# A change to a kernel

A Trainium2 kernel in raw Bass. Each change is traced through the code before it is run; then its result is given, and at the end why.

## The inputs

From the reference program:

~~~python
D_MODEL = 1024
BATCH = 1
SEQ = 256
DEPTH = 1
HEAD_DIM = 64
W_BR = D_MODEL // 2
N_BRANCH = 3
H_A = W_BR // HEAD_DIM
MOBA_BLOCK = 256
MOBA_TOPK = 3
MOBA_QCHUNK = 32
DIL_PAIRS = ((128, 1), (512, 4), (2048, 16))
N_DIL = len(DIL_PAIRS)
H_B = W_BR // HEAD_DIM
DIL_QCHUNK = 64
H_C = W_BR // HEAD_DIM
KV_C = 2
SWA_WINDOW = 128
N_BUCKETS = 32
REL_MAX_DIST = 2048
H_TOT = H_A + N_DIL * H_B + H_C
OFF_A = 0
OFF_B = H_A
OFF_C = H_A + N_DIL * H_B
EPS = 1e-6
NEG_INF = -1e30
SPLIT_SIZES = ([W_BR] * 4
               + [N_DIL * W_BR] * 3 + [W_BR]
               + [W_BR, KV_C * HEAD_DIM, KV_C * HEAD_DIM, W_BR]
               + [N_BRANCH * D_MODEL])
C_IN = int(sum(SPLIT_SIZES))
SPLIT_POINTS = [int(v) for v in np.cumsum(SPLIT_SIZES)[:-1]]
D_MIX = D_MODEL
ATTN_HEADS = (D_MIX // 2) // HEAD_DIM
ATTN_DIM = ATTN_HEADS * HEAD_DIM
CONV_DIM = D_MIX - ATTN_DIM
CONV_K = 3
IDX_HEADS = 8
IDX_DIM = 64
IDX_SCALE = (IDX_DIM ** -0.5) * (IDX_HEADS ** -0.5)
def setup_inputs(seed=0):
    out = dict(first_inputs(seed))
    for name, value in second_inputs(seed + 1).items():
        if name != "x":
            out[name + "_2"] = value
    return out
def setup_inputs(seed=0):
    import zlib
    import numpy as np
    out = dict(_drawn_inputs(seed))
    spreads = {}
    factors = {'ln_g': 3.984,
     'qk_g': 5.259,
     'sinks': 56.136,
     'norm1_g_2': 8.825,
     'q_norm_g_2': 64.0,
     'k_norm_g_2': 64.0,
     'kidx_norm_g_2': 48.888,
     'norm2_g_2': 8.0,
     'w_router_2': 3.931,
     'router_bias_2': 8.0,
     'w1_2': 3.971,
     'w3_2': 3.718,
     'w2_2': 3.7,
     'ws1_2': 3.541,
     'ws3_2': 3.36,
     'ws2_2': 3.353}
    for name, (base, spread) in spreads.items():
        noise = np.random.default_rng([zlib.crc32(name.encode()), seed]).standard_normal(out[name].shape)
        drawn = base * np.exp(spread * noise) if base else spread * noise
        out[name] = __import__('jax').numpy.asarray(drawn.astype(out[name].dtype))
    for name, factor in factors.items():
        out[name] = (out[name] * factor).astype(out[name].dtype)
    return out
~~~

## The kernel

This version passes the check below. Parts that the changes do not touch are left out, as marked.

~~~python
import math
import numpy as np
import concourse.bass as bass
from concourse import mybir
from contextlib import ExitStack
F32 = mybir.dt.float32
F32R = mybir.dt.float32r
I32 = mybir.dt.int32
ALU = mybir.AluOpType
ACT = mybir.ActivationFunctionType
AX = mybir.AxisListType
P = 128
TOK = 256
NT = TOK // P
DM = 1024
KT = DM // P
HD = 64
W_BR = 512
WK = W_BR // P
# ... lines 20 to 22 left out
N_EXP = 64
ED = 256
FT = ED // P
TOP_KEYS = 64
TOPK_STEPS = 1 + 2 * TOP_KEYS // 8 + 2
SCALE = HD ** -0.5
# ... lines 29 to 31 left out
NREL_PAD = 384
CH = 512
N_ADA = 6 * DM // CH
C_ID, C_CAUS, C_FREQ, C_TRI, C_IOTA, C_THR_ROW = 0, 128, 384, 392, 520, 648
C_COL, C_EXP, C_THR, C_N = 776, 777, 778, 779
# ... lines 37 to 71 left out
        for hf in range(2):
# ... lines 73 to 79 left out
    for it in steps:
        if it[0] in SPLIT_OF and (SPLIT_OF[it[0]], it[1]) not in jobs:
            jobs.append((SPLIT_OF[it[0]], it[1]))
    s = []
    for it in steps:
# ... lines 85 to 89 left out
        if it[0] not in SPLIT_OF and it[0] != "branch":
            continue
        nxt = None
        last_gate = it[0] == "proj" and CHUNKS[it[1]][0] == "gate" and CHUNKS[it[1]][3] % (2 * CH) == CH
        if (it[0] in SPLIT_OF and it[-1] == NT - 1 and not last_gate) or (it[0] == "branch" and it[2:] == (1, 1)):
# ... lines 95 to 170 left out
RING = 2
JOBS, JOB = [], {}
# ... lines 173 to 177 left out
for _at, _it in enumerate(SCHEDULE):
    _key = weights_used(_it)
    if _key:
# ... lines 181 to 185 left out
        LAST_AT[JOB[_key]] = _at
for _j in FIRST_AT:
    assert _j < RING or FIRST_AT[_j] > LAST_AT[_j - RING], (JOBS[_j], JOBS[_j - RING])
SPLITS = [k for k in JOBS if k[0] not in ("w_ada", "w_branch")]
# ... lines 190 to 196 stand in the diff
HEADS = [it[1] for it in SCHEDULE if it[0] == "score"]
UNITS = [(n, g) for n in HEADS for g in range(len(units_of(n)) if n < 24 else 1)]
UNIT = {ng: u for u, ng in enumerate(UNITS)}
# ... lines 200 to 222 left out
BODY = 4
UP, DOWN = 2 * KT * ED, FT * DM
N_SMALL = 15
N_LATE = 6
NV = 2 * N_EXP
MAX_WORK = N_EXP + TOK * 8 // (P + 1)
def build(nc, a, out):
    ctx = ExitStack()
    with ctx:
        def sb(name, shape, dt=F32, stack=ctx):
            return stack.enter_context(nc.sbuf_tensor(name, shape, dt))
        sems = {}
        def S(name):
            if name not in sems:
                sems[name] = ctx.enter_context(nc.semaphore(name))
            return sems[name]
# ... lines 239 to 245 stand in the diff
        ln_g = sb("ln_g_cols", [P, 3, KT])
        qk_g = sb("qk_g_cols", [P, 6])
        q_scale = sb("q_scale", [P, 3])
# ... lines 249 to 261 left out
        ring = sb("ring", [P, RING, 4096], F32, attention)
# ... lines 263 to 266 left out
        L = sb("logits", [P, 2, 3, 386], F32, attention)
# ... lines 268 to 272 left out
        first = ExitStack()
# ... lines 274 to 278 left out
        O = sb("O", [P, 2, NT, W_BR], F32, first)
# ... lines 280 to 286 left out
        operands = ExitStack()
        raw = sb("raw_weights", [P, 2, UP + DOWN], F32, operands)
        early = ExitStack()
        xT = sb("xT", [P, KT, TOK], F32, early)
# ... lines 291 to 307 stand in the diff
        x = sb("x", [P, NT, DM], F32, second)
        routing = ExitStack()
        w_router = sb("w_router", [P, KT, N_EXP], F32, routing)
        rbias = sb("router_bias", [P, N_EXP], F32, routing)
        rarg = sb("rarg", [P, 2, NT, N_EXP], F32, routing)
        rexp = sb("rexp", [P, 2, NT, N_EXP], F32, routing)
        sig = sb("sig", [P, NT, N_EXP], F32, routing)
# ... lines 315 to 321 stand in the diff
        place = sb("place", [NV, 1], F32, routing)
        order = sb("order", [NV, NV], F32, routing)
        top8 = sb("top8", [P, 2, 8], F32, routing)
# ... lines 325 to 333 left out
        R = sb("rows2", [P, NT, 26, HD], F32, mixer)
# ... lines 335 to 347 left out
        routing.close()
        moe = ExitStack()
# ... lines 350 to 364 stand in the diff
        acc_b, up_b, y_b = bank[0:4], bank[4:6], bank[6:8]
        hidden_b, turned_b = bank[4], bank[5]
        gather_b = [y_b[0], y_b[1], hidden_b, turned_b]
# ... lines 368 to 374 stand in the diff
            if kind == "k4":
                return slot.rearrange("p (k n) -> p k n", k=WK)
# ... lines 377 to 385 left out
        def raw_up(buf, kh, m):
            return buf[:, UP // 2 * m:UP // 2 * (m + 1)].rearrange("p (k n) -> p k n", k=KT)[:, 4 * kh:4 * kh + 4, :]
        def bank_taken(eng, n):
            eng.wait_ge(S(f"bank_free_{n % 2}"), n // 2 + 1)
        def job_ready(eng, j):
            eng.wait_ge(S(f"ring_loaded_{j % RING}"), 16 * (2 if JOBS[j][0] == "shared_up" else 1)
                        + 16 * sum(1 for i in range(j % RING, j, RING)))
        @block.sync
        def _(sp):
            d_rows = "(p k) n -> p k n"
            def load(j):
# ... lines 397 to 404 stand in the diff
                    elif last[0] == "branch":
                        sp.wait_ge(S("bank_full"), USE[last] + 1)
                    elif last[0] == "split":
                        sp.wait_ge(S("w_lo"), PIECES * (SPLITS.index(last[1:3]) + 1))
                if kind == "w_in":
                    _, c0, w, _ = CHUNKS[arg[0]]
                    src = a["w_in"][0].rearrange(d_rows, k=KT)[:, :, c0:c0 + w]
                    sp.dma_start(view(j, "kv" if w == 256 else "k8"), src).then_inc(done, 16)
                elif kind == "w_in_2":
                    _, c0, w, _ = CHUNKS2[arg[0]]
                    src = a["w_in_2"][0].rearrange(d_rows, k=KT)[:, :, c0:c0 + w]
                    sp.dma_start(view(j, "kiwi" if w == 72 else "k8"), src).then_inc(done, 16)
                elif kind == "w_ada":
                    src = a["w_ada_2"][0].rearrange(d_rows, k=KT)[:, :, CH * arg[0]:CH * arg[0] + CH]
                    sp.dma_start(view(j, "k8"), src).then_inc(done, 16)
                elif kind == "w_branch":
                    src = a["w_branch"][0, arg[0]].rearrange("(k p) n -> p k n", p=P)
                    sp.dma_start(view(j, "k4"), src).then_inc(done, 16)
                elif kind == "w_out":
                    src = a["w_out"][0].rearrange("(k p) n -> p k n", p=P)[:, :, CH * arg[0]:CH * arg[0] + CH]
                    sp.dma_start(view(j, "k8"), src).then_inc(done, 16)
                elif kind == "w_out_2":
                    src = a["w_out_2"][0].rearrange("(k p) n -> p k n", p=P)[:, :, CH * arg[0]:CH * arg[0] + CH]
# ... lines 428 to 435 left out
            for it in SCHEDULE:
# ... lines 437 to 443 left out
                if it[0] == "score" and it[1] < 24:
                    for g, (_, _, _, _, row) in enumerate(units_of(it[1])):
# ... lines 446 to 450 left out
                        if u >= BIAS_SLOTS:
                            sp.wait_ge(S("logits"), u - BIAS_SLOTS + 1)
                        src = bass.AP(rel_dram.tensor, row * NREL_PAD, [[1, P], [1, 2 * P]])
                        sp.dma_start(bias[:, u % BIAS_SLOTS, :], src).then_inc(S(f"bias_loaded_{u % BIAS_SLOTS}"), 16)
                if weights_used(it) == JOBS[at]:
                    load(at)
# ... lines 457 to 480 stand in the diff
                with sp.If(n_work > r - 1):
                    if r >= 2:
                        sp.wait_ge(S("down_lo"), 2 * (r - 1))
                    load_entry(r, r)
            with sp.Fori(1, -(-(MAX_WORK + 1) // BODY)) as m:
                for r in range(BODY):
                    i = m * BODY + r
                    with sp.If(n_work > i - 1):
                        sp.wait_ge(S("down_lo"), 2 * i - 2)
# ... lines 490 to 495 left out
        def _(gp):
# ... lines 497 to 509 left out
            for it in RESULTS:
# ... lines 511 to 514 left out
                if it[0] == "start":
# ... lines 516 to 528 left out
                    for i, s in enumerate((2, 5)):
                        gp.dma_start(gate_bc[:, i, :], a["b_ada_2"][0:1, s * DM:(s + 1) * DM].to_broadcast([P, DM])).then_inc(small, 16)
                if it == ("norm", 0):
                    bank_taken(gp, USE["out1", 1, 1])
                    late = S("late_loaded")
                    gp.dma_start(pos_i[:, :], a["positions_2"][0].rearrange("(t p) -> p t", p=P)).then_inc(late, 16)
                    for j in range(3):
                        gp.dma_start(conv_w[:, j, :], a["conv_w_2"][0, j].rearrange("(k p) -> p k", p=P)).then_inc(late, 16)
                    gp.dma_start(w_router[:, :, :], a["w_router_2"][0].rearrange("(p k) n -> p k n", k=KT)).then_inc(late, 16)
                    gp.dma_start(rbias[:, :], a["router_bias_2"].to_broadcast([P, N_EXP])).then_inc(late, 16)
# ... lines 539 to 544 stand in the diff
                if nth >= 1:
                    act.wait_ge(S("x_rstd"), nth)
                    act.wait_ge(S("x_scaled"), nth)
                act.activation(spare[:, 0:DM], x[:, t, :], ACT.Square, accum_out=msum[:, 0:1]).then_inc(S("x_squared"), 1)
# ... lines 549 to 559 left out
            for it in RESULTS:
# ... lines 561 to 658 left out
                if it[0] == "turn2":
                    for g in range(4):
                        for t in range(NT):
                            act.wait_ge(S("turned"), TURN[it + (g, t)] + 1)
                            nb = 4 if g < 3 else 1
                            act.activation(T2[:, 4 * g:4 * g + nb, t * P:(t + 1) * P],
                                           turn_b[:, 0:P * nb].rearrange("p (b n) -> p b n", b=nb), ACT.Copy,
                                           scale=SCALE if g == 0 else 1.0).then_inc(S("turn_free"), 1)
# ... lines 667 to 686 left out
                if it[0] == "flip":
# ... lines 688 to 690 left out
                    for g in range(ng):
# ... lines 692 to 694 left out
                            act.wait_ge(S("value_product"), 2 * (i - 1))
                        act.activation(PT[:, i % 2, g, :], flip_b[u % 2][:, 0:384], ACT.Copy).then_inc(S("probsT"), 1)
# ... lines 697 to 737 stand in the diff
                        for m in range(2):
# ... lines 739 to 758 stand in the diff
            def x_scale(x, t):
                nonlocal n_scaled
# ... lines 761 to 763 left out
            def bc(ap2, n):
                return ap2.unsqueeze(2).to_broadcast([ap2.shape[0], ap2.shape[1], n])
            n_gt = 0
            for it in RESULTS:
                kind0 = it[0]
                if kind0 in ("start", "norm"):
# ... lines 770 to 777 left out
                    def rest_of_x(n):
                        t, q = n // 2, n % 2
                        dve.wait_ge(S("a_hi"), (0 if kind0 == "start" else 8) + n + 1)
                        sl = (slice(None), slice(4 * q, 4 * q + 4), slice(t * P, (t + 1) * P))
# ... lines 782 to 1060 left out
                    def chain(ins):
                        nonlocal k
                        ins.then_inc(step, 1)
                        k += 1
                        dve.wait_ge(step, k)
# ... lines 1066 to 1117 left out
                    def chain(ins):
                        nonlocal k
                        ins.then_inc(step, 1)
                        k += 1
                        dve.wait_ge(step, k)
# ... lines 1123 to 1137 left out
                if kind0 == "router":
                    step = S("router_step")
                    k = 0
                    def chain(ins):
                        nonlocal k
                        ins.then_inc(step, 1)
                        k += 1
                        dve.wait_ge(step, k)
# ... lines 1146 to 1165 left out
                    chain(dve.reciprocal(gsum[:, :], gsum[:, :]))
                    for j in range(2):
                        ins = dve.tensor_copy(taken[:, :, N_EXP * j:N_EXP * j + N_EXP], sel[:, :, :])
# ... lines 1169 to 1175 stand in the diff
                    dve.tensor_scalar(used[:, :], counted, consts[:, C_THR:C_THR + 1], None, ALU.is_gt)\
                       .then_inc(S("used_ready"), 1)
                    for t in range(NT):
# ... lines 1179 to 1186 left out
                    dve.tensor_scalar(order[:, :], consts[:, C_IOTA:C_IOTA + NV], place[:, 0:1],
                                      used[:, 0:1], ALU.is_equal, ALU.mult).then_inc(S("order_ready"), 1)
# ... lines 1189 to 1192 left out
                    dve.tensor_copy(prow[:, :], y_b[0][:, 0:TOK]).then_inc(S("rows_turned"), 1)
                    dve.wait_ge(S("list_product"), 1)
                    dve.tensor_copy(work[0:1, 1:1 + 2 * NV], y_b[1][0:1, 0:2 * NV]).then_inc(S("work_ready"), 1)
                    dve.tensor_copy(work[0:1, 0:1], y_b[1][0:1, 2 * NV:2 * NV + 1]).then_inc(S("work_ready"), 1)
            for f in range(FT):
# ... lines 1198 to 1226 stand in the diff
                for r in range(BODY):
                    i = m4 * BODY + r
                    with dve.If(n_work > i):
# ... lines 1230 to 1257 stand in the diff
                    tmp = qn[:, hf, :]
                    o = x[:, t, hf * CH:hf * CH + CH]
                    dve.tensor_tensor(tmp, acc_b[2 * t + hf][:, :], gate_bc[:, 1, hf * CH:hf * CH + CH], ALU.mult)\
                       .then_inc(S("final_step"), 1)
                    dve.wait_ge(S("final_step"), 2 * t + hf + 1)
                    dve.tensor_tensor(o, o, tmp, ALU.add).then_inc(S("out_ready"), 1)
        @block.tensor
        def _(pe):
            PASSES = ((0, 0), (0, 1), (1, 0))
# ... lines 1267 to 1471 left out
            def up(w1, w3, f):
                for m, w in enumerate((w1, w3)):
                    for k in range(KT):
                        mm = pe.matmul(up_b[f][:, m * TOK:(m + 1) * TOK], w[:, k, f:ED:FT], xT[:, k, :],
                                       start=(k == 0), stop=(k == KT - 1))
                mm.then_inc(S(f"shared_up_{f}"), 1)
            def down(w2, f, first_of_all):
                for t in range(NT):
                    for hf in range(2):
# ... lines 1481 to 1495 stand in the diff
            pe.matmul(y_b[0][:, 0:NV], tri, taken[:, 0, :], start=True, stop=True)
            pe.matmul(y_b[0][:, NV:2 * NV], ones[:, :], taken[:, 0, :], start=True, stop=False)
            pe.matmul(y_b[0][:, NV:2 * NV], tri, taken[:, 1, :], start=False, stop=True)
# ... lines 1499 to 1503 left out
            pe.matmul(y_b[1][:, 0:1], tri, used[:, :], start=True, stop=True).then_inc(S("places_counted"), 1)
# ... lines 1505 to 1508 left out
            pe.wait_ge(S("order_ready"), 1)
            pe.matmul(y_b[1][0:1, 0:NV], consts[:, C_EXP:C_EXP + 1], order[:, :], start=True, stop=True)
# ... lines 1511 to 1591 stand in the diff
    ratio = (np.log(np.maximum(dist, 1).astype(np.float32) / np.float32(16)) / np.float32(math.log(2048 / 16)))
    large = np.minimum(16 + (ratio * np.float32(16)).astype(np.int32), 31)
# ... lines 1594 to 1636 left out
~~~

## The check

Each version is built for the chip and then run in the instruction-level simulator with its race detector on. The run must end, and the outputs must be finite and agree with the reference within bounds. A version can fail by a data race, a semaphore race, a deadlock, NaN or inf, wrong values, a read of memory that it has not written, or a refusal by the build. The simulator fills memory that was never written with NaN and refuses most reads of bytes that still belong to an earlier tile.

## Change 1, to the kernel above

~~~diff
--- before.py
+++ after.py
@@ -190,7 +190,7 @@
 for _key in (("shared_up",), ("shared_down",)):
     JOB[_key] = len(JOBS)
     JOBS.append(_key)
-RING_OFFSET = (RING - 1 - JOB["shared_up",]) % RING
+RING_OFFSET = -JOB["shared_up",] % RING
 BANKED = [it for it in SCHEDULE if it[0] in SPLIT_OF or it[0] == "branch"]
 RESULTS = [it[1:] if it[0] == "drain" else it for it in SCHEDULE if it[0] not in SPLIT_OF and it[0] != "branch"]
 USE = {it: n for n, it in enumerate(BANKED)}
@@ -239,7 +239,8 @@
         ctx.enter_context(nc.allow_non_contiguous_dma(reason="small vectors onto partitions"))
         rel_dram = nc.dram_tensor("rel_rows", (40, NREL_PAD), F32, kind="Internal").ap()
         place_rows = nc.dram_tensor("place_rows", (NV, TOK), F32, kind="Internal").ap()
-        place_cols = nc.dram_tensor("place_cols", (P, NV, 2 * NT), F32, kind="Internal").ap()
+        place_cols = nc.dram_tensor("place_cols", (P, NV, 3 * NT), F32, kind="Internal").ap()
+        h2_rows = nc.dram_tensor("h2_rows", (TOK, DM), F32, kind="Internal").ap()
         consts = sb("consts", [P, C_N])
         ident = consts[:, C_ID:C_ID + P]
         ones = sb("ones", [P, P])
@@ -291,17 +292,17 @@
         early.close()
         y_hi = sb("y_hi", [P, DM], F32R, operands)
         y_lo = sb("y_lo", [P, DM], F32R, operands)
-        x_hi = sb("x_hi", [P, NT, KT, P], F32R, operands)
-        x_lo = sb("x_lo", [P, NT, KT, P], F32R, operands)
+        h2 = sb("h2", [P, NT, DM], F32, operands)
+        xg = sb("x_gathered", [P, 2, DM], F32, operands)
         hs = sb("hs", [P, FT, TOK], F32, operands)
         hT = sb("hT", [P, FT, TOK], F32, operands)
         row4 = sb("block_rows", [P, BODY, TOK], F32, operands)
-        col4 = sb("block_cols", [P, BODY, 2 * NT], F32, operands)
+        col4 = sb("block_cols", [P, BODY, 3 * NT], F32, operands)
         down_lo = sb("down_lo", [P, FT, DM], F32R, operands)
         xe_hi = sb("x_block_hi", [P, KT, P], F32R, operands)
         xe_lo = sb("x_block_lo", [P, KT, P], F32R, operands)
-        pick = sb("pick", [P, 2, NT, P], F32R, operands)
-        put = sb("put", [P, 2, TOK], F32R, operands)
+        pick = sb("pick", [P, 2, NT, P], F32, operands)
+        put = sb("put", [P, TOK], F32R, operands)
         sb("operands_end", [P, 1152], F32, operands)
         second = ExitStack()
         work = sb("work", [1, 1 + 2 * NV], I32, second)
@@ -315,7 +316,7 @@
         sel = sb("sel", [P, NT, N_EXP], F32, routing)
         taken = sb("taken", [P, NT, NV], F32, routing)
         ranks = sb("ranks", [P, NT, NV], F32, routing)
-        pcol = sb("pcol", [P, NV, 2 * NT], F32, routing)
+        pcol = sb("pcol", [P, NV, 3 * NT], F32, routing)
         prow = sb("prow", [NV, TOK], F32, routing)
         gsum = sb("gsum", [P, NT], F32, routing)
         used = sb("used", [NV, 1], F32, routing)
@@ -350,15 +351,15 @@
         down_hi = sb("down_hi", [P, FT, DM], F32R, moe)
         h_hi = sb("h_hi", [P, FT, P], F32R, moe)
         h_lo = sb("h_lo", [P, FT, P], F32R, moe)
-        gcol = sb("block_gates", [P, 1], F32, moe)
-        sb("routing_end", [P, 224], F32, moe)
+        gcol = sb("block_gates", [P, BODY, 1], F32, moe)
+        tok = sb("block_tokens", [P, BODY, 1], I32, moe)
+        sb("routing_end", [P, 472], F32, moe)
         he = hT[:, 0, :]
         up_hi = sb("up_hi", [P, 2, KT, 2, ED], F32R, moe)
         up_lo = sb("up_lo", [P, 2, KT, 2, ED], F32R, moe)
         moe.close()
         second.close()
         operands.close()
-        raw_flat = raw[:, :, :].rearrange("p r n -> p (r n)")
         bank = [ctx.enter_context(nc.psum_tensor(f"bank{i}", [P, 512], F32)) for i in range(8)]
         proj_b, score_b, flip_b, value_b, turn_b = bank[0:2], bank[2:4], bank[4:6], bank[6], bank[7]
         wide_b = [turn_b, score_b[0]]
@@ -368,7 +369,7 @@
         block = ctx.enter_context(nc.Block())
         def view(j, kind):
             if kind == "down":
-                return raw_flat[:, RING * 4096:RING * 4096 + DOWN].rearrange("p (f n) -> p f n", f=FT)
+                return ring[:, (j + RING_OFFSET) % RING, 0:DOWN].rearrange("p (f n) -> p f n", f=FT)
             slot = ring[:, (j + RING_OFFSET) % RING, :]
             if kind == "k8":
                 return slot.rearrange("p (k n) -> p k n", k=KT)
@@ -397,8 +398,6 @@
                 kind, arg = JOBS[j][0], JOBS[j][1:]
                 done = S(f"ring_loaded_{j % RING}")
                 if j >= RING:
-                    if kind == "shared_down":
-                        sp.wait_ge(S("bank_full"), len(BANKED))
                     last = LAST_STEP.get(j - RING, ("none",))
                     if last[0] == "ada":
                         sp.wait_ge(S("ada_summed"), last[1] + 1)
@@ -457,24 +456,32 @@
                     at += 1
             for j in range(at, len(JOBS)):
                 load(j)
+            for t in range(NT):
+                sp.wait_ge(S("h2_copied"), 2 * t + 2)
+                sp.dma_start(h2_rows[t * P:(t + 1) * P, :], h2[:, t, :]).then_inc(S("h2_stored"), 16)
             sp.wait_ge(S("rows_turned"), 1)
             sp.dma_start(place_rows, prow[:, :]).then_inc(S("places_stored"), 16)
+            sp.wait_ge(S("token_columns"), NT)
             sp.dma_start(place_cols, pcol[:, :, :]).then_inc(S("places_stored"), 16)
             sp.wait_ge(S("places_stored"), 32)
             sp.wait_ge(S("work_ready"), 2)
             n_work = sp.value_load(work[0:1, 0:1], min_val=0, max_val=MAX_WORK)
+            def load_columns(i, r):
+                v = sp.value_load(work[0:1, bass.ds(i + 1 + NV, 1)], min_val=0, max_val=NV - 1)
+                sp.dma_start(col4[:, r, :].unsqueeze(1), place_cols[:, bass.ds(v, 1), :]).then_inc(S(f"columns_loaded_{r}"), 16)
             def load_entry(i, r):
-                v = sp.value_load(work[0:1, bass.ds(i + 1 + NV, 1)], min_val=0, max_val=NV - 1)
-                done = S(f"places_loaded_{r}")
-                sp.dma_start(col4[:, r, :].unsqueeze(1), place_cols[:, bass.ds(v, 1), :]).then_inc(done, 16)
-                sp.dma_start(row4[:, r, :], place_rows[bass.ds(v, 1), :].to_broadcast([P, TOK])).then_inc(done, 16)
                 e = sp.value_load(work[0:1, bass.ds(i + 1, 1)], min_val=0, max_val=N_EXP - 1)
                 for m, name in enumerate(("w1_2", "w3_2")):
                     src = a[name][0].rearrange("e (p k) n -> p e (k n)", k=KT)[:, bass.ds(e, 1), :]
-                    sp.dma_start(raw[:, r % 2][:, UP // 2 * m:UP // 2 * (m + 1)].unsqueeze(1), src)\
+                    sp.dma_start(raw[:, 1 - r % 2][:, UP // 2 * m:UP // 2 * (m + 1)].unsqueeze(1), src)\
                       .then_inc(S(f"up_loaded_{r}"), 16)
                 src = a["w2_2"][0].rearrange("e (p f) n -> p e (f n)", f=FT)[:, bass.ds(e, 1), :]
-                sp.dma_start(raw[:, r % 2][:, UP:].unsqueeze(1), src).then_inc(S(f"down_loaded_{r}"), 16)
+                sp.dma_start(raw[:, 1 - r % 2][:, UP:].unsqueeze(1), src).then_inc(S(f"down_loaded_{r}"), 16)
+                v = sp.value_load(work[0:1, bass.ds(i + 1 + NV, 1)], min_val=0, max_val=NV - 1)
+                sp.dma_start(row4[:, r, :], place_rows[bass.ds(v, 1), :].to_broadcast([P, TOK])).then_inc(S(f"row_loaded_{r}"), 16)
+                load_columns(i + 2, (r + 2) % BODY)
+            for r in range(2):
+                load_columns(r, r)
             for r in range(BODY):
                 if r == 1:
                     sp.wait_ge(S("block_done"), 1)
@@ -539,6 +546,48 @@
                 if it in NTH_NORM:
                     kind = CHUNKS[it[1]][0] if it[0] == "proj" else CHUNKS2[it[1]][0]
                     inverse_root({"kv": 2, "kiwi": 1}.get(kind, 8), HD, "head_sums", NTH_NORM[it] + 1, "head_rstd")
+                if it[0] == "router":
+                    gp.wait_ge(S("consts_loaded"), 16)
+                    for t in range(NT):
+                        gp.tensor_scalar(pcol[:, :, NT + 2 * t + 1], consts[:, C_COL:C_COL + 1].to_broadcast([P, NV]),
+                                         float(t * P), None, ALU.add).then_inc(S("token_columns"), 1)
+            def make_pick(i, r, loads):
+                gp.wait_ge(S("consts_loaded"), 16)
+                gp.wait_ge(S(f"columns_loaded_{r}"), 16 * loads)
+                if not (isinstance(i, int) and i < 2):
+                    gp.wait_ge(S("tokens_product"), i - 1)
+                gp.sem_inc(S("picks_begun"), 1)
+                for t in range(NT):
+                    gp.tensor_scalar(pick[:, r % 2, t, :], consts[:, C_IOTA:C_IOTA + P], col4[:, r, t:t + 1], None, ALU.is_equal)\
+                      .then_inc(S("pick_ready"), 1)
+            def gather_rows(i, r):
+                gp.wait_ge(S("h2_stored"), 16 * NT)
+                gp.wait_ge(S("tokens_ready"), i + 1)
+                if not (isinstance(i, int) and i < 2):
+                    gp.wait_ge(S("rows_turned_in_1"), i - 1)
+                gp.sem_inc(S("gathers_begun"), 1)
+                gp.indirect_dma_start(out=xg[:, r % 2, :], out_offset=None, in_=h2_rows,
+                                      in_offset=bass.IndirectOffsetOnAxis(ap=tok[:, r, 0:1], axis=0))\
+                  .then_inc(S(f"rows_gathered_{r}"), 16)
+            for i in range(2):
+                make_pick(i, i, 1)
+            for i in range(2):
+                gather_rows(i, i)
+            gp.wait_ge(S("work_ready"), 2)
+            n_work = gp.value_load(work[0:1, 0:1], min_val=0, max_val=MAX_WORK)
+            with gp.Fori(0, -(-MAX_WORK // BODY)) as m4, gp.If(n_work > m4 * BODY):
+                for r in range(BODY):
+                    i = m4 * BODY + r
+                    with gp.If(n_work > i):
+                        after = (r + 2) % BODY
+                        make_pick(i + 2, after, m4 + 1 + (r + 2) // BODY)
+                        gp.wait_ge(S("consts_loaded"), 16)
+                        gp.wait_ge(S("block_done"), i + 1)
+                        gp.wait_ge(S(f"row_loaded_{r}"), 16 * (m4 + 1))
+                        gp.sem_inc(S("puts_begun"), 1)
+                        gp.tensor_scalar(put[:, :], row4[:, r, :], consts[:, C_COL:C_COL + 1], None, ALU.is_equal)\
+                          .then_inc(S("put_ready"), 1)
+                        gather_rows(i + 2, after)
         @block.scalar
         def _(act):
             def x_square(x, t, nth):
@@ -697,41 +746,35 @@
                 if it[0] == "router":
                     act.wait_ge(S("router_args"), 2)
                     act.activation(rexp[:, :, :, :], rarg[:, :, :, :], ACT.Exp).then_inc(S("router_exp"), 1)
+            for t in range(NT):
+                for q in range(2):
+                    act.wait_ge(S("h2_turned"), 2 * t + q + 1)
+                    act.activation(h2[:, t, q * CH:(q + 1) * CH], bank[2 * t + q][:, :], ACT.Copy).then_inc(S("h2_copied"), 1)
             for f in range(FT):
                 act.wait_ge(S(f"shared_up_{f}"), 1)
                 act.activation(hs[:, f, :], up_b[f][:, 0:TOK], ACT.Silu).then_inc(S(f"shared_silu_{f}"), 1)
-            for k in range(KT // 2):
-                for t in range(NT):
-                    n = 2 * k + t
-                    act.wait_ge(S("h2_turned"), n + 1)
-                    act.activation(x_hi[:, t, 2 * k:2 * k + 2, :],
-                                   y_b[t][:, 0:2 * P].rearrange("p (b n) -> p b n", b=2), ACT.Copy)\
-                       .then_inc(S("x_hi_ready"), 1)
-            def copy_block(nth, q, z):
-                act.wait_ge(S(f"gathered_{q}{z}"), nth)
-                act.activation((xe_hi, xe_lo)[z][:, 4 * q:4 * q + 4, :],
-                               gather_b[2 * q + z][:, :].rearrange("p (b n) -> p b n", b=4), ACT.Copy)\
-                   .then_inc(S(f"block_ready_{q}{z}"), 1)
+            def round_rows(i):
+                for q in range(2):
+                    act.wait_ge(S(f"rows_turned_in_{q}"), i + 1)
+                    act.activation(xe_hi[:, 4 * q:4 * q + 4, :], y_b[q][:, :].rearrange("p (b n) -> p b n", b=4), ACT.Copy)\
+                       .then_inc(S(f"x_hi_ready_{q}"), 1)
             def round_up_weights(r, kh, m):
-                act.activation(up_hi[:, r % 2, 4 * kh:4 * kh + 4, m, :], raw_up(raw[:, r % 2, :], kh, m), ACT.Copy)\
+                act.activation(up_hi[:, r % 2, 4 * kh:4 * kh + 4, m, :], raw_up(raw[:, 1 - r % 2, :], kh, m), ACT.Copy)\
                    .then_inc(S("up_hi"), 1)
             act.wait_ge(S("up_loaded_0"), 32)
             for kh in range(2):
                 for m in range(2):
                     round_up_weights(0, kh, m)
-            for q in range(2):
-                for z in range(2):
-                    copy_block(1, q, z)
+            round_rows(0)
             act.wait_ge(S("work_ready"), 2)
             n_work = act.value_load(work[0:1, 0:1], min_val=0, max_val=MAX_WORK)
             with act.Fori(0, -(-MAX_WORK // BODY)) as m4, act.If(n_work > m4 * BODY):
                 for r in range(BODY):
                     i = m4 * BODY + r
                     with act.If(n_work > i):
-                        act.wait_ge(S("block_done"), i + 1)
                         act.wait_ge(S(f"down_loaded_{r}"), 16 * (m4 + 1))
                         for f in range(FT):
-                            act.activation(down_hi[:, f, :], raw[:, r % 2][:, UP + f * DM:UP + (f + 1) * DM], ACT.Copy)\
+                            act.activation(down_hi[:, f, :], raw[:, 1 - r % 2][:, UP + f * DM:UP + (f + 1) * DM], ACT.Copy)\
                                .then_inc(S("down_hi"), 1)
                         nxt = (r + 1) % BODY
                         act.wait_ge(S(f"up_loaded_{nxt}"), 32 * (m4 + 1 + (r + 1) // BODY))
@@ -739,20 +782,17 @@
                             round_up_weights(nxt, 0, m)
                         act.wait_ge(S("up_done"), i + 1)
                         act.activation(hs[:, 0, :], hidden_b[:, 0:ED], ACT.Silu).then_inc(S("silu_done"), 1)
-                        copy_block(i + 2, 0, 0)
-                        copy_block(i + 2, 0, 1)
+                        round_rows(i + 1)
                         act.wait_ge(S("h_turned"), i + 1)
                         act.activation(h_hi[:, :, :], turned_b[:, 0:ED].rearrange("p (f n) -> p f n", f=FT), ACT.Copy)\
                            .then_inc(S("h_hi_ready"), 1)
-                        copy_block(i + 2, 1, 0)
-                        round_up_weights(nxt, 1, 0)
-                        act.wait_ge(S("gates_ready"), i + 1)
+                        for m in range(2):
+                            round_up_weights(nxt, 1, m)
+                        act.wait_ge(S("block_done"), i + 1)
                         for hf in range(2):
                             act.wait_ge(S(f"down_{hf}"), i + 1)
-                            act.activation(y_hi[:, hf * CH:(hf + 1) * CH], y_b[hf][:, :], ACT.Copy, scale=gcol[:, 0:1])\
+                            act.activation(y_hi[:, hf * CH:(hf + 1) * CH], y_b[hf][:, :], ACT.Copy, scale=gcol[:, r, 0:1])\
                                .then_inc(S(f"y_hi_{hf}"), 1)
-                        copy_block(i + 2, 1, 1)
-                        round_up_weights(nxt, 1, 1)
         @block.vector
         def _(dve):
             n_scaled = 0
@@ -1169,7 +1209,7 @@
                         ins.then_inc(S("taken_ready"), 1)
                     for t in range(NT):
                         for j in range(2):
-                            chain(dve.tensor_scalar(pcol[:, N_EXP * j:N_EXP * j + N_EXP, NT + t], sig[:, t, :],
+                            chain(dve.tensor_scalar(pcol[:, N_EXP * j:N_EXP * j + N_EXP, NT + 2 * t], sig[:, t, :],
                                                     gsum[:, t:t + 1], ROUTED, ALU.mult, ALU.mult))
                     dve.wait_ge(S("ranked"), 1)
                     counted = y_b[0][:, 2 * NV:2 * NV + 1]
@@ -1198,29 +1238,27 @@
                 dve.wait_ge(S(f"shared_silu_{f}"), 1)
                 dve.tensor_tensor(hT[:, f, :], hs[:, f, :], up_b[f][:, TOK:2 * TOK], ALU.mult)\
                    .then_inc(S(f"shared_h_{f}"), 1)
-            for k in range(KT // 2):
-                for t in range(NT):
-                    n = 2 * k + t
-                    dve.wait_ge(S("x_hi_ready"), n + 1)
-                    sl = x_hi[:, t, 2 * k:2 * k + 2, :]
-                    dve.tensor_tensor(x_lo[:, t, 2 * k:2 * k + 2, :],
-                                      y_b[t][:, 0:2 * P].rearrange("p (b n) -> p b n", b=2), sl.bitcast(F32),
-                                      ALU.subtract).then_inc(S("x_lo_ready"), 1)
-            def make_picks(r, loads):
-                dve.wait_ge(S(f"places_loaded_{r}"), loads)
-                dve.tensor_tensor(pick[:, r % 2], consts[:, C_IOTA:C_IOTA + P].unsqueeze(1).to_broadcast([P, NT, P]),
-                                  bc(col4[:, r, 0:NT], P), ALU.is_equal).then_inc(S("pick_ready"), 1)
-                dve.tensor_scalar(put[:, r % 2, :], row4[:, r, :], consts[:, C_COL:C_COL + 1], None, ALU.is_equal)\
-                   .then_inc(S("put_ready"), 1)
+            def take_tokens(i, r):
+                dve.wait_ge(S("tokens_product"), i + 1)
+                dve.tensor_copy(gcol[:, r, :], hidden_b[:, 0:1]).then_inc(S("gates_ready"), 1)
+                dve.tensor_copy(tok[:, r, :], hidden_b[:, 1:2]).then_inc(S("tokens_ready"), 1)
+            def rest_of_rows(i):
+                for q in range(2):
+                    dve.wait_ge(S(f"x_hi_ready_{q}"), i + 1)
+                    sl = slice(4 * q, 4 * q + 4)
+                    dve.tensor_tensor(xe_lo[:, sl, :], y_b[q][:, :].rearrange("p (b n) -> p b n", b=4),
+                                      xe_hi[:, sl, :].bitcast(F32), ALU.subtract).then_inc(S(f"x_lo_ready_{q}"), 1)
             def rest_of_up_weights(i, r, kh, m):
                 dve.wait_ge(S("up_hi"), 4 * i + 2 * kh + m + 1)
-                dve.tensor_tensor(up_lo[:, r % 2, 4 * kh:4 * kh + 4, m, :], raw_up(raw[:, r % 2, :], kh, m),
+                dve.tensor_tensor(up_lo[:, r % 2, 4 * kh:4 * kh + 4, m, :], raw_up(raw[:, 1 - r % 2, :], kh, m),
                                   up_hi[:, r % 2, 4 * kh:4 * kh + 4, m, :].bitcast(F32), ALU.subtract)\
                    .then_inc(S("up_lo"), 1)
-            make_picks(0, 32)
+            for i in range(2):
+                take_tokens(i, i)
             for kh in range(2):
                 for m in range(2):
                     rest_of_up_weights(0, 0, kh, m)
+            rest_of_rows(0)
             dve.wait_ge(S("work_ready"), 2)
             n_work = dve.value_load(work[0:1, 0:1], min_val=0, max_val=MAX_WORK)
             with dve.Fori(0, -(-MAX_WORK // BODY)) as m4, dve.If(n_work > m4 * BODY):
@@ -1230,28 +1268,25 @@
                         nxt = (r + 1) % BODY
                         for f in range(FT):
                             dve.wait_ge(S("down_hi"), 2 * i + f + 1)
-                            dve.tensor_tensor(down_lo[:, f, :], raw[:, r % 2][:, UP + f * DM:UP + (f + 1) * DM],
+                            dve.tensor_tensor(down_lo[:, f, :], raw[:, 1 - r % 2][:, UP + f * DM:UP + (f + 1) * DM],
                                               down_hi[:, f, :].bitcast(F32), ALU.subtract).then_inc(S("down_lo"), 1)
-                        dve.wait_ge(S("block_done"), i + 1)
-                        make_picks(nxt, 32 * (m4 + 1 + (r + 1) // BODY))
                         for m in range(2):
                             rest_of_up_weights(i + 1, nxt, 0, m)
-                        dve.wait_ge(S("gates_gathered"), i + 1)
-                        dve.tensor_copy(gcol[:, :], turned_b[:, ED:ED + 1]).then_inc(S("gates_ready"), 1)
                         dve.wait_ge(S("silu_done"), i + 1)
                         dve.tensor_tensor(he, hs[:, 0, :], hidden_b[:, ED:2 * ED], ALU.mult).then_inc(S("h_done"), 1)
+                        rest_of_rows(i + 1)
                         dve.wait_ge(S("h_hi_ready"), i + 1)
                         dve.tensor_tensor(h_lo[:, :, :], turned_b[:, 0:ED].rearrange("p (f n) -> p f n", f=FT),
                                           h_hi[:, :, :].bitcast(F32), ALU.subtract).then_inc(S("h_lo_ready"), 1)
-                        rest_of_up_weights(i + 1, nxt, 1, 0)
-                        dve.wait_ge(S("gates_ready"), i + 1)
+                        take_tokens(i + 2, (r + 2) % BODY)
+                        for m in range(2):
+                            rest_of_up_weights(i + 1, nxt, 1, m)
                         for hf in range(2):
                             dve.wait_ge(S(f"y_hi_{hf}"), i + 1)
                             c = slice(hf * CH, (hf + 1) * CH)
-                            dve.scalar_tensor_tensor(out=y_lo[:, c], in0=y_b[hf][:, :], scalar=gcol[:, 0:1],
+                            dve.scalar_tensor_tensor(out=y_lo[:, c], in0=y_b[hf][:, :], scalar=gcol[:, r, 0:1],
                                                      in1=y_hi[:, c].bitcast(F32), op0=ALU.mult, op1=ALU.subtract)\
                                .then_inc(S(f"y_lo_{hf}"), 1)
-                        rest_of_up_weights(i + 1, nxt, 1, 1)
             dve.wait_ge(S("experts_summed"), 1)
             for t in range(NT):
                 for hf in range(2):
@@ -1481,15 +1516,17 @@
                         mm = pe.matmul(acc_b[2 * t + hf][:, :], hT[:, f, t * P:(t + 1) * P], w2[:, f, hf * CH:hf * CH + CH],
                                        start=first_of_all, stop=False, skip_group_check=True)
                 return mm
+            for t in range(NT):
+                for q in range(2):
+                    for b in range(4):
+                        k = 4 * q + b
+                        mm = pe.transpose(bank[2 * t + q][:, b * P:(b + 1) * P], xT[:, k, t * P:(t + 1) * P], ident)
+                    mm.then_inc(S("h2_turned"), 1)
             j = JOB["shared_up",]
             job_ready(pe, j)
             pe.wait_ge(S("probsT"), len(UNITS))
             wv = view(j, "up")
-            for f in range(FT):
-                up(wv[:, 0], wv[:, 1], f)
-            for n in (1, 2):
-                bank_taken(pe, len(BANKED) - n)
-            pe.wait_ge(S("logits"), len(UNITS))
+            up(wv[:, 0], wv[:, 1], 0)
             pe.wait_ge(S("taken_ready"), 2)
             pe.wait_ge(S("valued"), 64)
             tri = consts[:, C_TRI:C_TRI + P]
@@ -1511,81 +1548,89 @@
             pe.matmul(y_b[1][0:1, NV:2 * NV], consts[:, C_COL:C_COL + 1], order[:, :], start=True, stop=True)
             pe.matmul(y_b[1][0:1, 2 * NV:2 * NV + 1], used[:, :], ones[:, 0:1], start=True, stop=True)\
               .then_inc(S("list_product"), 1)
-            pe.wait_ge(S("work_ready"), 2)
-            for k in range(KT // 2):
-                for t in range(NT):
-                    if k >= 1:
-                        pe.wait_ge(S("x_lo_ready"), 2 * (k - 1) + t + 1)
-                    for b in range(2):
-                        mm = pe.transpose(y_b[t][:, b * P:(b + 1) * P], xT[:, 2 * k + b, t * P:(t + 1) * P], ident)
-                    mm.then_inc(S("h2_turned"), 1)
+            up(wv[:, 0], wv[:, 1], 1)
             j = JOB["shared_down",]
             job_ready(pe, j)
+            pe.wait_ge(S("h2_copied"), 2 * NT)
             for f in range(FT):
                 pe.wait_ge(S(f"shared_h_{f}"), 1)
                 mm = down(view(j, "down"), f, f == 0)
             mm.then_inc(S("block_done"), 1)
-            def gather(r, q, z):
-                for b in range(4):
-                    for t in range(NT):
-                        mm = pe.matmul(gather_b[2 * q + z][:, b * P:(b + 1) * P], (x_hi, x_lo)[z][:, t, 4 * q + b, :],
-                                       pick[:, r % 2, t, :], start=(t == 0), stop=(t == 1))
-                mm.then_inc(S(f"gathered_{q}{z}"), 1)
+            def find_tokens(i, r):
+                pe.wait_ge(S("pick_ready"), NT * i + NT)
+                for t in range(NT):
+                    mm = pe.matmul(hidden_b[:, 0:2], pick[:, r % 2, t, :], col4[:, r, NT + 2 * t:NT + 2 * t + 2],
+                                   start=(t == 0), stop=(t == 1))
+                mm.then_inc(S("tokens_product"), 1)
+            def turn_rows(r, loads):
+                pe.wait_ge(S(f"rows_gathered_{r}"), 16 * loads)
+                for q in range(2):
+                    for b in range(4):
+                        k = 4 * q + b
+                        mm = pe.transpose(y_b[q][:, b * P:(b + 1) * P], xg[:, r % 2, k * P:(k + 1) * P], ident)
+                    mm.then_inc(S(f"rows_turned_in_{q}"), 1)
+            def scatter(hf, n):
+                pe.wait_ge(S(f"y_lo_{hf}"), n)
+                for t in range(NT):
+                    for part in (y_hi, y_lo):
+                        mm = pe.matmul(acc_b[2 * t + hf][:, :], put[:, t * P:(t + 1) * P],
+                                       part[:, hf * CH:hf * CH + CH], start=False, stop=False, skip_group_check=True)
+                return mm
             DOWN_PASSES = [(f, 0, z) for f in range(FT) for z in range(2)] + [(f, 1, 0) for f in range(FT)]
-            pe.wait_ge(S("x_lo_ready"), KT)
-            pe.wait_ge(S("pick_ready"), 1)
-            for q in range(2):
-                for z in range(2):
-                    gather(0, q, z)
+            def expert_block(i, r, nxt_loads):
+                nxt = (r + 1) % BODY
+                pe.wait_ge(S("tokens_ready"), i + 2)
+                for k in range(KT):
+                    if k % 4 == 0:
+                        pe.wait_ge(S(f"x_lo_ready_{k // 4}"), i + 1)
+                        pe.wait_ge(S("up_lo"), 4 * i + k // 2 + 2)
+                    for n, (zx, zw) in enumerate(PASSES):
+                        mm = pe.matmul(hidden_b[:, :], (xe_hi, xe_lo)[zx][:, k, :],
+                                       (up_hi, up_lo)[zw][:, r % 2, k].rearrange("p m n -> p (m n)"),
+                                       start=(k == 0 and n == 0), stop=(k == KT - 1 and n == 2))
+                mm.then_inc(S("up_done"), 1)
+                first = isinstance(i, int)
+                if not first:
+                    for hf in range(2):
+                        pe.wait_ge(S(f"y_lo_{hf}"), i)
+                turn_rows(nxt, nxt_loads)
+                if not first:
+                    pe.wait_ge(S("put_ready"), i)
+                    scatter(0, i)
+                pe.wait_ge(S("h_done"), i + 1)
+                for f in range(FT):
+                    mm = pe.transpose(turned_b[:, f * P:(f + 1) * P], he[:, f:ED:FT], ident)
+                mm.then_inc(S("h_turned"), 1)
+                if not first:
+                    scatter(1, i).then_inc(S("block_done"), 1)
+                find_tokens(i + 2, (r + 2) % BODY)
+                pe.wait_ge(S("h_hi_ready"), i + 1)
+                pe.wait_ge(S("down_lo"), 2 * i + 2)
+                for hf in range(2):
+                    pe.wait_ge(S(f"x_lo_ready_{hf}"), i + 2)
+                    for n, (f, zh, zw) in enumerate(DOWN_PASSES):
+                        if hf == 0 and n == 2 * FT:
+                            pe.wait_ge(S("h_lo_ready"), i + 1)
+                        mm = pe.matmul(y_b[hf][:, :], (h_hi, h_lo)[zh][:, f, :],
+                                       (down_hi, down_lo)[zw][:, f, hf * CH:hf * CH + CH],
+                                       start=(n == 0), stop=(n == len(DOWN_PASSES) - 1))
+                    mm.then_inc(S(f"down_{hf}"), 1)
+            for i in range(2):
+                if i:
+                    pe.wait_ge(S("tokens_ready"), i)
+                find_tokens(i, i)
+            turn_rows(0, 1)
             n_work = pe.value_load(work[0:1, 0:1], min_val=0, max_val=MAX_WORK)
-            with pe.Fori(0, -(-MAX_WORK // BODY)) as m4, pe.If(n_work > m4 * BODY):
-                for r in range(BODY):
-                    i = m4 * BODY + r
-                    nxt = (r + 1) % BODY
+            expert_block(0, 0, 1)
+            with pe.Fori(0, -(-(MAX_WORK - 1) // BODY)) as m4, pe.If(n_work > m4 * BODY + 1):
+                for b in range(BODY):
+                    i = m4 * BODY + (b + 1)
                     with pe.If(n_work > i):
-                        pe.wait_ge(S("block_ready_11"), i + 1)
-                        for t in range(NT):
-                            mm = pe.matmul(turned_b[:, ED:ED + 1], pick[:, r % 2, t, :].bitcast(F32),
-                                           col4[:, r, NT + t:NT + t + 1], start=(t == 0), stop=(t == 1))
-                        mm.then_inc(S("gates_gathered"), 1)
-                        for k in range(KT):
-                            if k % 4 == 0:
-                                pe.wait_ge(S("up_lo"), 4 * i + k // 2 + 2)
-                            for n, (zx, zw) in enumerate(PASSES):
-                                mm = pe.matmul(hidden_b[:, :], (xe_hi, xe_lo)[zx][:, k, :],
-                                               (up_hi, up_lo)[zw][:, r % 2, k].rearrange("p m n -> p (m n)"),
-                                               start=(k == 0 and n == 0), stop=(k == KT - 1 and n == 2))
-                        mm.then_inc(S("up_done"), 1)
-                        pe.wait_ge(S("pick_ready"), i + 2)
-                        gather(nxt, 0, 0)
-                        gather(nxt, 0, 1)
-                        pe.wait_ge(S("h_done"), i + 1)
-                        pe.wait_ge(S("gates_ready"), i + 1)
-                        for f in range(FT):
-                            mm = pe.transpose(turned_b[:, f * P:(f + 1) * P], he[:, f:ED:FT], ident)
-                        mm.then_inc(S("h_turned"), 1)
-                        gather(nxt, 1, 0)
-                        pe.wait_ge(S("h_hi_ready"), i + 1)
-                        pe.wait_ge(S("down_lo"), 2 * i + 2)
-                        for hf in range(2):
-                            pe.wait_ge(S(f"block_ready_0{hf}"), i + 2)
-                            for n, (f, zh, zw) in enumerate(DOWN_PASSES):
-                                if hf == 0 and n == 2 * FT:
-                                    pe.wait_ge(S("h_lo_ready"), i + 1)
-                                mm = pe.matmul(y_b[hf][:, :], (h_hi, h_lo)[zh][:, f, :],
-                                               (down_hi, down_lo)[zw][:, f, hf * CH:hf * CH + CH],
-                                               start=(n == 0), stop=(n == len(DOWN_PASSES) - 1))
-                            mm.then_inc(S(f"down_{hf}"), 1)
-                        gather(nxt, 1, 1)
-                        pe.wait_ge(S("put_ready"), i + 1)
-                        for hf in range(2):
-                            pe.wait_ge(S(f"y_lo_{hf}"), i + 1)
-                            for t in range(NT):
-                                for part in (y_hi, y_lo):
-                                    mm = pe.matmul(acc_b[2 * t + hf][:, :], put[:, r % 2, t * P:(t + 1) * P],
-                                                   part[:, hf * CH:hf * CH + CH], start=False, stop=False,
-                                                   skip_group_check=True)
-                        mm.then_inc(S("block_done"), 1)
+                        expert_block(i, (b + 1) % BODY, m4 + 1 + (b + 2) // BODY)
+            pe.wait_ge(S("put_ready"), n_work)
+            for hf in range(2):
+                mm = scatter(hf, n_work)
+            mm.then_inc(S("block_done"), 1)
             pe.matmul(y_b[0][0:1, 0:1], ones[:, 0:1], ones[:, 0:1], start=True, stop=True).then_inc(S("experts_summed"), 1)
 def rel_bucket(dist):
     dist = np.maximum(dist, 0)
~~~

### Trace

1. Hunks in order.
- `RING_OFFSET` puts `shared_up` in ring slot 0.
- `place_cols` grows to 3·NT columns; DRAM `h2_rows` is new.
- `h2` and `xg` replace `x_hi` and `x_lo`; `col4` is wider, `pick` is F32, `put` is single.
- `pcol` widens; `gcol` gets BODY slots; `tok` is new; the filler goes from 224 to 472.
- `shared_down` moves to a ring slot and loses its `bank_full` wait.
- Sync stores `h2`, loads columns two blocks ahead, and uses `raw[:, 1 - r % 2]`.
- GpSimd makes token columns, picks, puts and gathers.
- Scalar, vector and tensor are re-pipelined: block i−1 is scattered inside block i. The `work_ready`, `bank_taken` and `logits` waits leave the tensor stream.

2. Does the SBUF layout still line up? `early` holds only `xT`, 8·256·4 = 8192 bytes. `y_hi` plus `y_lo` is 8192, so `h2` starts beyond `xT`, and `h2` and `xg` match the old sizes. `col4` adds 32 bytes and `put` loses 1024, so `second` starts 992 bytes lower. `pcol` adds 128·2·4 = 1024. The `moe` side adds 248·4 = 992, plus `tok` and the `gcol` growth. With 32-byte slots that sums to 1024, so `up_hi` still starts at the end of the routing region. What the 992-byte shift of `x` meets in `first` is in lines left out; no printed line shows an overlap.

3. Do ring and raw collide? UP+DOWN = 4096+2048 = 6144 floats. Taking `raw` at the ring base, `shared_up` is 0..4095 and `shared_down` 4096..6143. Entry 0 goes to `raw[:, 1]`, 6144..12287, disjoint from both. Entry 1 goes to `raw[:, 0]` after `block_done` ≥ 1, when both shared products are finished. Entry i later waits `down_lo` ≥ 2(i−1), the last read of the raw weights of block i−2. `shared_down` goes where job J−1 was, and `load` still waits for that job's last step (`w_lo` when it is split). This closes.

4. Are banks 0 to 3 free for the `h2` transposes? They now carry no wait of their own. They read the final `xT`, which is normalised from `x` after the last projections were evacuated, so the removed `bank_taken` and `logits` conditions should follow through the `xT` dependency. The bank of the router product and the waits before it are left out. The shared `up` on banks 4 and 5 ran without a router wait in the old code, which excludes those two only. This stays an unseen point.

5. Who reads `h2`? Scalar copies each bank after `h2_turned`; sync waits `h2_copied` 2 then 4 and stores. The gathers wait `h2_stored` ≥ 32, both stores in full. Before `down` starts the accumulators in the same banks, tensor waits `h2_copied` ≥ 4. Closed.

6. Tensor reads `work` without `work_ready`. Is that a race? Sync waits `work_ready` 2 before `load_columns`; the load raises `columns_loaded_r`, GpSimd waits on it and raises `pick_ready`, and tensor waits `pick_ready` in `find_tokens`. The chain orders `pe.value_load`, and also the reuse of `y_b[1]` by `turn_rows`.

7. Are the new values right? `pcol` holds the place in 0..1, gate at NT+2t and token number at NT+2t+1, all columns written before the store: GpSimd by `token_columns` ≥ 2, vector before `rows_turned`. `find_tokens` multiplies pick[token, slot] by col[token, (gate, token)], giving [slot, 2]; fp32 operands keep token numbers below 256 exact. An empty slot gives gate 0 and token 0, a valid row. The gathered row turned by chunks of 128 gives the `xT` layout, since `h2` was turned with the same k.

8. Prelude. Picks 0 and 1 raise `pick_ready` to 4. `find_tokens(0)` needs 2 and reuses bank 4 after `shared_h_0`. The second waits `tokens_ready` 1, so vector has read the bank. Gather 0 waits `tokens_ready` 1; `turn_rows(0, 1)` waits 16. Block 0 waits `tokens_ready` 2, `x_lo_ready_q` 1, `up_lo` 2 and 4. It closes.

9. Middle block, i = 5. Tensor waits `tokens_ready` 7, from `take_tokens(6)` in block 4. `turn_rows(6)` uses slot 2: b = 0 in trip m4 = 1 has (b+1)%4 = 1, and loads 1+1+(2//4) = 2, the second gather in slot 2. Tensor first waits `y_lo` 5, so the results of block 4 in `y_b` were read. `scatter` waits `put_ready` 5, the put of block 4, which needed `block_done` 5, raised in `expert_block(4)`. The put of block 5 needs `block_done` 6, raised after both halves of block 4 are scattered, so the single `put` buffer is safe.

10. Does a cycle form? GpSimd trip 5 runs `make_pick(7)` (needs `tokens_product` 6, made in block 3), then the put, then gather 7 (needs `tokens_ready` 8 and `rows_turned_in_1` 6). In block 5, `find_tokens(7)` needs `pick_ready` 16, raised before that put. `find_tokens` comes before the `h_hi_ready` wait, and scalar reaches that through `round_rows(6)`, whose rows tensor turned earlier. Gather 6 belongs to GpSimd trip 4. Each wait looks backward.

11. Scalar lost its early `block_done` wait before `down_hi`. Can it overwrite weights in use? In the previous block it waited `down_0` and `down_1`, so those products had read `down_hi`; vector waited `y_hi_1`, which follows `down_1`, before the next `down_lo`. Before `y_hi` is rewritten, the moved `block_done` ≥ i+1 covers the scatter.

12. Are the other ring slots safe? `col4` slot (i+2)%4 held block i−2, whose tokens vector took before `down_lo` 2(i−1). `row4` of block i−4 was read by its put, whose scatter precedes `h_turned` of block i−3, also before that count. `xg` waits `rows_turned_in_1`, raised by the last transpose; TensorE matmuls complete in program order. `gcol` and `tok` have four slots, and reuse follows the y and gather chains. Scalar's `gcol` read has no `gates_ready` wait, but `tokens_ready` comes from the next vector instruction, tensor waits on it, and scalar waits on `down_hf`.

13. Last block, i = n−1. `turn_rows(n)` needs gather n, issued in GpSimd trip n−2 or the prelude. Columns n+1 come with entry n−1, rows n from trip n−2, weights from entry n since `n_work > r - 1`. `find_tokens(n+1)` has its pick. List entries past the end are zero through `order`, hence in range; 79+2+1+128 stays below 257. The tail waits `put_ready` n and `y_lo` n, then scatters, and the closing product in `y_b[0]` follows. For n = 1 the loop is skipped and the tail still serves block 0.

14. Operand legality. GpSimd touches only SBUF in the picks, put and token columns. Indirect DMA is on GpSimd, as the Trainium skill's DMA page requires. `put`, `y_hi` and `y_lo` are all F32R; `pick` and `col4` are both F32. Each vector instruction has at most one PSUM input.

15. No fault follows from the printed lines. The riskiest access is the early write of banks 0 to 3. It is closed against the old projections and logits by `xT` itself, and left open only for an unseen router bank, with the 992-byte shift a second unseen point. The gather and put pipeline, the largest addition, closes by `tokens_ready`, `rows_turned_in_1` and `block_done`. The forecast is a pass.

Verdict before the run: it passes the check (chance of passing: 71 in 100).

### Result

The version passed the check. It also gave the right result on a Trainium2 chip.

## Why change 1 passed

A near version failed with a data race:

~~~text
RaceCondition: Single-core race (core 0)
WRITE(raw_weights) without proper synchronization with prior op READ(ring) which is PE instruction #2599, but this WRITE is only synchronized with PE instructions through #2598. The current op is SDMA packets on HWDGE queue of SP (qSPDynamicHW) engines 0,1,2,3,4,5,6,7,8,9,10,11,12,13,14,15 (#106 on engine 0).
Prior Instruction I-7473 :  PE Matmult out=[dt.float32@bank5_set:[[512, 128], [1, 256]]] in=[dt.float32@xT_set:[[2048, 128], [1, 256]], dt.float32@ring_set+4097:[[8192, 128], [2, 128]]] start_tensor_calc=True stop_tensor_calc=False tile_size=(128, 128) tile_position=(0, 0) 
[cut]
~~~

From that version to this one (the hunks that bear on the fault; 6 others are left out):

~~~diff
--- before.py
+++ after.py
@@ -191,5 +191,5 @@
     JOB[_key] = len(JOBS)
     JOBS.append(_key)
-RING_OFFSET = (RING - 1 - JOB["shared_up",]) % RING
+RING_OFFSET = -JOB["shared_up",] % RING
 BANKED = [it for it in SCHEDULE if it[0] in SPLIT_OF or it[0] == "branch"]
 RESULTS = [it[1:] if it[0] == "drain" else it for it in SCHEDULE if it[0] not in SPLIT_OF and it[0] != "branch"]
@@ -371,5 +370,5 @@
         def view(j, kind):
             if kind == "down":
-                return raw_flat[:, RING * 4096:RING * 4096 + DOWN].rearrange("p (f n) -> p f n", f=FT)
+                return ring[:, (j + RING_OFFSET) % RING, 0:DOWN].rearrange("p (f n) -> p f n", f=FT)
             slot = ring[:, (j + RING_OFFSET) % RING, :]
             if kind == "k8":
@@ -477,8 +474,8 @@
                 for m, name in enumerate(("w1_2", "w3_2")):
                     src = a[name][0].rearrange("e (p k) n -> p e (k n)", k=KT)[:, bass.ds(e, 1), :]
-                    sp.dma_start(raw[:, r % 2][:, UP // 2 * m:UP // 2 * (m + 1)].unsqueeze(1), src)\
+                    sp.dma_start(raw[:, 1 - r % 2][:, UP // 2 * m:UP // 2 * (m + 1)].unsqueeze(1), src)\
                       .then_inc(S(f"up_loaded_{r}"), 16)
                 src = a["w2_2"][0].rearrange("e (p f) n -> p e (f n)", f=FT)[:, bass.ds(e, 1), :]
-                sp.dma_start(raw[:, r % 2][:, UP:].unsqueeze(1), src).then_inc(S(f"down_loaded_{r}"), 16)
+                sp.dma_start(raw[:, 1 - r % 2][:, UP:].unsqueeze(1), src).then_inc(S(f"down_loaded_{r}"), 16)
                 v = sp.value_load(work[0:1, bass.ds(i + 1 + NV, 1)], min_val=0, max_val=NV - 1)
                 sp.dma_start(row4[:, r, :], place_rows[bass.ds(v, 1), :].to_broadcast([P, TOK])).then_inc(S(f"row_loaded_{r}"), 16)
~~~

The easiest place to break is the expert-weight load into `raw`, which overlays `ring`. This change moves `up(wv[:, 0], wv[:, 1], 1)` below the `list_product` matmul. The kernel before ran both `up` halves first, so the sync wait on `work_ready`, which follows `list_product`, also protected the reads of `shared_up`.

In the near version `(RING - 1 - JOB["shared_up",]) % RING` puts `shared_up` in slot 1, floats 4096 to 8191. Entry 0 goes to `raw[:, 0]`, floats 0 to 6143, and its `w2_2` part covers 4096 to 6143. The message's prior read, `ring_set+4097` step 2 into `bank5`, is the late half: f = 1, `w1`, k = 0. Synchronization only through #2598 fits a wait that ends just before it. The write is likely the `w2_2` load; the message prints no offset.

Here `shared_up` is 0 to 4095, `shared_down` 4096 to 6143, and entry 0 uses `raw[:, 1 - r % 2]`, 6144 to 12287. Entry 1 takes `raw[:, 0]` only after `sp.wait_ge(S("block_done"), 1)`, raised after both shared products.

The deciding rule comes from the code and the message: a write over bytes that another engine reads needs a wait covering the last read. The simulator's pass and the correct run on the chip were separate runs.

The trace in hindsight. The forecast was right. Step 3 decided it: its ranges 0..4095, 4096..6143 and 6144..12287 recount correctly, and `block_done` ≥ 1 guards entry 1. It did not say that, with the waits left as they are, the late second `up` half needs a placement like this.

Step 12 has one false phrase: "whose scatter precedes `h_turned`". Only `scatter(0, i)` does; `scatter(1, i)` is issued after it. The `put_ready` wait before half 0 still orders the `row4` read.

Steps 2 and 4 rested on left-out lines, and the 32-byte slots in step 2 on a guess. The pass shows that neither the 992-byte shift nor the early writes of banks 0 to 3 failed the check. Step 15 named those banks riskiest; the ring overlay was riskier.

To carry over. When a matmul moves below the product whose result releases a weight load, recompute which floats of an overlaid buffer it still reads. Then check that the first load lands elsewhere or waits for a later count.
